# A change to a kernel

A Trainium2 kernel in raw Bass. Each change is traced through the code before it is run; then its result is given, and at the end why.

## The inputs

From the reference program:

~~~python
D_MODEL = 1024
BATCH = 1
SEQ = 512
DEPTH = 1
DEC_BATCH = 1
DEC_SEQ = 1024
PAST_LEN = 128
RMS_EPS = 1e-6
ATT_HEADS = 4
ATT_QK_DIM = 64
ATT_V_DIM = 2 * ATT_QK_DIM
ATT_WIDTH = ATT_HEADS * ATT_V_DIM
ROPE_DIM = ATT_QK_DIM // 4
ROPE_THETA = 500000.0
Q_BLOCK = 128
SSM_HEADS = 8
SSM_HEAD_DIM = 64
SSM_WIDTH = SSM_HEADS * SSM_HEAD_DIM
SSM_GROUPS = 2
SSM_STATE = 128
CONV_WIDTH = 5
CHUNK = 128
DT_MIN = 0.001
DT_MAX = 0.1
MIX_WIDTH = ATT_WIDTH + SSM_WIDTH
Q_COLS = ATT_HEADS * 2 * ATT_QK_DIM
K_COLS = ATT_HEADS * 2 * ATT_QK_DIM
V_COLS = ATT_WIDTH
Z_COLS = SSM_WIDTH
XBC_COLS = SSM_WIDTH + 2 * SSM_GROUPS * SSM_STATE
DT_COLS = 2 * SSM_HEADS
IN_COLS = Q_COLS + K_COLS + V_COLS + Z_COLS + XBC_COLS + DT_COLS
IN_SPLITS = (Q_COLS, Q_COLS + K_COLS, Q_COLS + K_COLS + V_COLS,
             Q_COLS + K_COLS + V_COLS + Z_COLS,
             Q_COLS + K_COLS + V_COLS + Z_COLS + XBC_COLS)
N_EXPERTS = 16
EXPERT_FF = 1024
CAPACITY_FACTOR = 2
~~~

The reference program's inputs, by name, type and shape:

~~~text
x_prompt: float32 [1, 512, 1024]
x_sample: float32 [1, 1024, 1024]
norm1_g: float32 [1, 1024]
w_in: float32 [1, 1024, 3088]
lam_qk: float32 [1, 4, 64]
attn_sub_g: float32 [1, 128]
conv_w: float32 [1, 5, 1024]
conv_b: float32 [1, 1024]
dt_bias: float32 [1, 2, 8]
a_log: float32 [1, 2, 8]
d_skip: float32 [1, 8]
ssm_norm_g: float32 [1, 512]
w_out: float32 [1, 1024, 1024]
norm2_g: float32 [1, 1024]
w_router: float32 [1, 1024, 16]
w_gate: float32 [1, 16, 1024, 1024]
w_up: float32 [1, 16, 1024, 1024]
w_down: float32 [1, 16, 1024, 1024]
final_g: float32 [1024]
~~~

## The kernel

This version passes the check below. Parts that the changes do not touch are left out, as marked.

~~~python
from contextlib import ExitStack
import concourse.bass as bass
from concourse import mybir
ALU = mybir.AluOpType
ACT = mybir.ActivationFunctionType
AX = mybir.AxisListType
F32 = mybir.dt.float32
F32R = mybir.dt.float32r
BF16 = mybir.dt.bfloat16
U32 = mybir.dt.uint32
P = 128
D = 1024
KT = D // P
CW = 256
BLK = 512
TPB = BLK // P
EPS = 1e-6
LAM_INIT = 0.2
HEADS = 4
SH = 8
NE = 16
NM = 25
NCH = 13
NR = 13
SEQS = [(0, 8, (0, 1), 128), (8, 4, (2,), 64)]
NT = 12
FIRST_CHUNK = {0: 0, 1: 13, 2: 30}
FIRST_OUT_CHUNK = (26, 43)
MOE_CHUNK = 47
ECH = 12
TILES = 20
TOK = 192
PAR = {}
# ... lines 34 to 38 left out
NPAR = _at
CST = {n: (i * P, i * P + P) for i, n in enumerate(("ident", "cum_f", "cum_b", "neg_f", "neg_b", "rot", "ones"))}
NCST = P * len(CST)
class Order:
    def __init__(self, engine, sem):
        self.engine, self.sem, self.n = engine, sem, 0
    def step(self, ins):
        self.n += 1
        ins.then_inc(self.sem, 1)
    def wait(self):
        self.engine.wait_ge(self.sem, self.n)
    def link(self, ins):
        self.step(ins)
        self.wait()
def hybrid_encoder(nc, x, w_in, w_out, w_moe, params, consts, rope, gains, y):
    ctx = ExitStack()
    KB = 1024
    base = 16640
    def at(name, kb, shape, dt=F32):
        return nc.alloc_sbuf_tensor_at(name, shape, dt, offset=base + int(kb * KB) // 32 * 32)
    def sem(name):
        return ctx.enter_context(nc.semaphore(name))
    with ctx:
# ... lines 62 to 69 left out
        LX = 1028
        xbc = at("xbc", 128, [P, 8, LX])
        S0 = 160.25
# ... lines 73 to 106 left out
        xe_s = at("xe_s", 48, [P, D])
        xe_p = at("xe_p", 52, [P, D])
        xT = at("xT", 56, [P, KT, 2 * TOK], F32R)
        hid = at("hid", 68, [P, KT, 2 * TOK], F32R)
# ... lines 111 to 115 left out
        ye_p = at("ye_p", 92, [64, D])
        tp = at("tp", 96, [64, 2, 2 * CW])
# ... lines 118 to 120 left out
        old = (MOE_CHUNK % 2, 1 - MOE_CHUNK % 2)
        moe_raw = [wraw[:, old[0], :], wraw[:, old[1], :], wraw_x[:, 0, :], wraw_x[:, 1, :]]
        moe_hi = [whi[:, old[0]], whi[:, old[1]], whi_x[:, 0], whi_x[:, 1]]
        moe_lo = [wlo[:, old[0]], wlo[:, old[1]], wlo_x[:, 0], wlo_x[:, 1]]
        down_hi, down_lo = (whi, whi_x), (wlo, wlo_x)
        moe_src = [8 + old[j - 8] if j in (8, 9) else j for j in range(ECH)]
        yin = at("yin", 100, [P, 4, D])
        yout = at("yout", 116, [P, 3, D])
        gain = at("gain", 184.5, [P, D])
        junk = at("junk", 188.5, [P, D], BF16)
        osq = at("osq", 188.5, [P, 512])
        cst = at("cst", 190.5, [P, NCST])
        par = at("par", 194, [P, NPAR])
        o = 194 + NPAR * 4 / KB + 0.1
        small = at("small", o, [P, 8, NT])
# ... lines 136 to 146 left out
        gate_s = at("gate_s", o + 2.4, [P, NE])
        gate_p = at("gate_p", o + 2.5, [64, NE])
        idx_s = at("idx_s", o + 2.6, [P, NE], U32)
        idx_p = at("idx_p", o + 2.7, [64, NE], U32)
        gcur_s = at("gcur_s", o + 2.8, [P, 1])
        gcur_p = at("gcur_p", o + 2.85, [64, 1])
        gi_s = at("gi_s", o + 2.9, [P, 1], U32)
        gi_p = at("gi_p", o + 2.95, [64, 1], U32)
        si_s = at("si_s", o + 3.0, [P, 1], U32)
        si_p = at("si_p", o + 3.05, [64, 1], U32)
        pmark2 = at("pmark2", o + 3.3, [1, 8])
        pmark = at("pmark", o + 3.2, [1, 8])
        mark = at("mark", o + 3.1, [1, 16])
        mark2 = at("mark2", o + 4.7, [1, 16])
        psum = ctx.enter_context(nc.psum_tensor("psum", [P, 8 * 512], F32))
        pb = [psum[:, i * 512:(i + 1) * 512] for i in range(8)]
        z_dram = nc.dram_tensor("z_scratch", (3, P, 4, BLK), F32).ap()
        h2_dram = nc.dram_tensor("h2_scratch", (NT * P, D), F32).ap()
        acc_dram = nc.dram_tensor("acc_scratch", (NT * P, D), F32).ap()
        def c(name):
            a, b = CST[name]
            return cst[:, a:b]
        def p_(name, i=None, n=None):
            a, b = PAR[name]
            return par[:, a:b] if i is None else par[:, a + i:a + i + (n or 1)]
        ident = c("ident")
        cst_in, par_in = sem("cst_in"), sem("par_in")
        gain_in = sem("gain_in")
# ... lines 175 to 179 left out
        w_hi_done, w_lo_done = sem("w_hi_done"), sem("w_lo_done")
# ... lines 181 to 217 left out
        xs_in, xp_in = sem("xs_in"), sem("xp_in")
        xturn, xhi_done, xlo_done = sem("xturn"), sem("xhi_done"), sem("xlo_done")
        tile_done, red_done, silu_done, hm_done = sem("tile_done"), sem("red_done"), sem("silu_done"), sem("hm_done")
        hhi_done, hlo_done = sem("hhi_done"), sem("hlo_done")
        ys_done, tp_done, yp_done = sem("ys_done"), sem("tp_done"), sem("yp_done")
        sc_s, sc_p = sem("sc_s"), sem("sc_p")
        y_in = [sem(f"y_in{i}") for i in range(4)]
        fss, fms, frms, fy = sem("fss"), sem("fms"), sem("frms"), sem("fy")
        y_out = [sem(f"y_out{i}") for i in range(3)]
        half_added, adds_done, scattered = sem("half_added"), sem("adds_done"), sem("scattered")
        block = ctx.enter_context(nc.Block())
        def block_tile(b):
            return {0: 0, 1: TPB, 2: 0}[b]
        def chunk_used(eng, g):
            if g < 0:
                return
            for s in (1, 0):
                if g >= FIRST_OUT_CHUNK[s] and (s == 1 or g < FIRST_CHUNK[2]):
                    nt = SEQS[s][1]
                    done = 4 * SEQS[0][1] if s else 0
                    eng.wait_ge(op_done, done + nt * (g - FIRST_OUT_CHUNK[s] + 1))
                    return
            b = max(b for b in range(3) if g >= FIRST_CHUNK[b])
            eng.wait_ge(col_done, NM * b + min(2 * (g - FIRST_CHUNK[b] + 1), NM))
        def turn_bank(t, q):
            return pb[(6, 4)[t % 2] + q]
        def down_banks(half):
            return (pb[4], pb[5]) if half == 0 else (pb[2], pb[3])
        def turned(kk):
            return pb[6 + kk % 2].rearrange("p (k n) -> p k n", k=2)[:, :, 0:TOK]
        def used(j):
            return 2 * (j + 1) if j < 8 else 16 + 2 * ((j - 8) // 2 + 1)
        def row_bank(n):
            return pb[(2, 3, 6, 7)[n % 4]]
        Q_PIECES = ((0, 0), (0, 1), (1, 1), (1, 0))
        def q_pieces(u):
            return (Q_PIECES[0:1], Q_PIECES[1:2], Q_PIECES[2:4], ())[u % 4]
        def k_pieces(u, nt):
            return [c_ for c_ in range(2) if u % nt == nt // 2 - 2 + c_]
        def phase(eng, n, but=None):
            for s in (phase_act, phase_dve, phase_pool):
                if s is not but:
                    eng.wait_ge(s, n)
        @block.sync
        def _(sp):
            sp.dma_start(cst[:, :], consts).then_inc(cst_in, 16)
            sp.dma_start(par[:, :], params).then_inc(par_in, 16)
            def load(g, src):
                if g >= 2:
                    sp.wait_ge(w_lo_done, g - 1)
                sp.dma_start(wraw[:, g % 2, :], src).then_inc(raw_in[g % 2], 16)
            sp.wait_ge(xin_in[1], 16)
            for s, (_, _, blocks, _) in enumerate(SEQS):
                for b in blocks:
                    for j in range(NCH):
                        load(FIRST_CHUNK[b] + j, w_in[j])
                for j in range(4):
                    load(FIRST_OUT_CHUNK[s] + j, w_out[j])
            load(MOE_CHUNK, w_moe[0])
            load(MOE_CHUNK + 1, w_moe[1])
            phase(sp, 13)
            for i in (2, 3):
                sp.dma_start(moe_raw[i], w_moe[i]).then_inc(moe_raw_in[i][0], 16)
            def load_moe(e, j):
                sp.wait_ge(w_lo_done, e * ECH + (MOE_CHUNK + j + 1))
                i = ECH * ((j + 4) // ECH) + moe_src[(j + 4) % ECH]
                sp.dma_start(moe_raw[j % 4], w_moe[bass.ds(e * ECH + i, 1), :, :].rearrange("a p n -> (a p) n")
                             ).then_inc(moe_raw_in[j % 4][0], 16)
            with sp.Fori(0, NE - 1) as e:
                for j in range(ECH):
                    load_moe(e, j)
            for j in range(ECH - 4):
                sp.wait_ge(w_lo_done, (NE - 1) * ECH + MOE_CHUNK + j + 1)
                sp.dma_start(moe_raw[j % 4], w_moe[(NE - 1) * ECH + moe_src[j + 4]]).then_inc(moe_raw_in[j % 4][0], 16)
            sp.wait_ge(sc_s, 16 * NE)
            sp.wait_ge(sc_p, 16 * NE)
            for t in range(NT + 3):
                if t < NT:
                    if t >= 4:
                        sp.wait_ge(fy, t - 3)
                    sp.dma_start(yin[:, t % 4, :], acc_dram[t * P:(t + 1) * P, :]).then_inc(y_in[t % 4], 16)
                if t >= 3:
                    i = t - 3
                    sp.wait_ge(fy, i + 1)
                    sp.dma_start(y[i * P:(i + 1) * P, :], yout[:, i % 3, :]).then_inc(y_out[i % 3], 16)
            for i in range(3):
                sp.wait_ge(y_out[i], 16 * (NT // 3))
        @block.gpsimd
        def _(pool):
            own = Order(pool, own_pool)
            def load_tile(t):
                if t >= 2:
                    pool.wait_ge(h_turned, 2 * (t - 1))
                pool.dma_start(xin[:, t % 2, :], x[t * P:(t + 1) * P, :]).then_inc(xin_in[t % 2], 16)
            load_tile(0)
            load_tile(1)
            pool.dma_start(gain[:, :], gains[0]).then_inc(gain_in, 16)
            for s, (t0, nt, blocks, cap) in enumerate(SEQS):
                ph = 7 * s
                L = nt * P
# ... lines 318 to 444 left out
            phase(pool, 14, phase_pool)
            def gather(e1, first=False):
                if not first:
                    pool.wait_ge(adds_done, e1 * 2 - 1)
                pool.wait_ge(idx_ready, e1 + 1)
                pool.tensor_tensor(pmark[:, 0:1], pmark[:, 1:2], pmark[:, 2:3], ALU.add).then_inc(adds_done, 1)
                pool.indirect_dma_start(out=xe_s[:, :], out_offset=None, in_=h2_dram,
                                        in_offset=bass.IndirectOffsetOnAxis(ap=gi_s[:, 0:1], axis=0)
                                        ).then_inc(xs_in, 16)
                pool.indirect_dma_start(out=xe_p[0:64, :], out_offset=None, in_=h2_dram,
                                        in_offset=bass.IndirectOffsetOnAxis(ap=gi_p[:, 0:1], axis=0)
                                        ).then_inc(xp_in, 16)
            def expert(e, last):
                if not last:
                    pool.wait_ge(xturn, (e + 1) * 4)
                    gather(e + 1)
                pool.wait_ge(cur_ready, e + 1)
                pool.wait_ge(ys_done, e * 2 + 3)
                pool.wait_ge(yp_done, e * 2 + 2)
                pool.wait_ge(adds_done, e * 2 + (1 if last else 2))
                pool.tensor_tensor(pmark[:, 0:1], pmark[:, 1:2], pmark[:, 2:3], ALU.add).then_inc(adds_done, 1)
                pool.indirect_dma_start(out=acc_dram, in_=ye_s[:, :], in_offset=None, compute_op=ALU.add,
                                        out_offset=bass.IndirectOffsetOnAxis(ap=si_s[:, 0:1], axis=0)
                                        ).then_inc(sc_s, 16)
                pool.indirect_dma_start(out=acc_dram, in_=ye_p[:, :], in_offset=None, compute_op=ALU.add,
                                        out_offset=bass.IndirectOffsetOnAxis(ap=si_p[:, 0:1], axis=0)
                                        ).then_inc(sc_p, 16)
                pool.wait_ge(sc_s, e * 16 + 16)
                pool.wait_ge(sc_p, e * 16 + 16)
                pool.wait_ge(scattered, e + 1)
                pool.tensor_tensor(pmark[:, 3:4], pmark[:, 1:2], pmark[:, 2:3], ALU.add).then_inc(scattered, 1)
            pool.memset(pmark[:, :], 0.0).then_inc(own_pool, 1)
            pool.memset(pmark2[:, :], 0.0).then_inc(scattered, 1)
            own.n += 1
            own.wait()
            gather(0, True)
            pool.dma_start(gain[:, :], gains[2]).then_inc(gain_in, 16)
            with pool.Fori(0, NE - 1) as e:
                expert(e, False)
            expert(NE - 1, True)
        @block.scalar
        def _(act):
            own = Order(act, own_act)
            tables = []
            def split(g):
                act.wait_ge(raw_in[g % 2], 16 * (g // 2 + 1))
                chunk_used(act, g - 2)
                act.activation(whi[:, g % 2, :, :], wraw[:, g % 2, :].rearrange("p (k n) -> p k n", k=KT), ACT.Copy
                               ).then_inc(w_hi_done, 1)
            def rms(t):
                act.wait_ge(xin_in[t % 2], 16 * (t // 2 + 1))
                act.activation(junk[:, :], xin[:, t % 2, :], ACT.Square, accum_out=small[:, 0, t:t + 1]
                               ).then_inc(ss_done, 1)
                act.wait_ge(ms_done, t + 1)
                act.activation(small[:, 2, t:t + 1], small[:, 1, t:t + 1], ACT.Sqrt).then_inc(rms_done, 1)
# ... lines 500 to 506 left out
            def end():
                act.activation(mark[0:1, 4:5], mark[0:1, 5:6], ACT.Copy).then_inc(phase_act, 1)
            def use_table(function):
                tables.append(function)
                act.activation(mark2[0:1, len(tables):len(tables) + 1], mark2[0:1, 0:1], function)
# ... lines 512 to 529 left out
            for s, (t0, nt, blocks, cap) in enumerate(SEQS):
                ph = 7 * s
                L = nt * P
# ... lines 533 to 592 left out
                for u in range(4 * nt + 2):
                    U = 4 * t0 + u
# ... lines 595 to 604 left out
                    if u >= 2:
                        w = u - 2
                        W = 4 * t0 + w
# ... lines 608 to 728 left out
                end()
            phase(act, 14, phase_act)
            def turned_out(n, pairs):
                for kk in pairs:
                    act.wait_ge(xturn, n * 4 + kk + 1)
                    act.activation(xT[:, 2 * kk:2 * kk + 2, 0:TOK], turned(kk), ACT.Copy).then_inc(xhi_done, 1)
            def expert(e, last):
                act.activation(mark2[0:1, 15:16], mark2[0:1, 0:1], ACT.Silu)
                for j in range(ECH):
                    if not (last and j >= ECH - 2):
                        i = j + 2
                        landed, before = moe_raw_in[i % 4]
                        act.wait_ge(landed, e * (16 * ECH // 4) + 16 * (before + i // 4 + 1))
                        act.wait_ge(tile_done, e * TILES + 2 + (used(j - 2) if j >= 2 else 0))
                        act.activation(moe_hi[i % 4], moe_raw[i % 4].rearrange("p (k n) -> p k n", k=KT), ACT.Copy
                                       ).then_inc(w_hi_done, 1)
                    if j < 8 and j % 2:
                        for ft in range(2):
                            act.wait_ge(red_done, e * 16 + 4 + 2 * (j - 1) + ft + 1)
                            act.wait_ge(hm_done, e * 8 + 2 + j - 1)
                            act.activation(sg[:, ft, :], gr[:, ft, :], ACT.Silu).then_inc(silu_done, 1)
                    if j in (2, 4, 6, 7):
                        f0 = j - 2 if j < 7 else 6
                        for ft in range(2):
                            act.wait_ge(hm_done, e * 8 + 2 + f0 + ft + 1)
                            act.activation(hid[:, f0 + ft, 0:TOK], hm[:, ft, :], ACT.Copy).then_inc(hhi_done, 1)
                    if j == 7 and not last:
                        turned_out(e + 1, (0, 1))
                    if j in (9, 11):
                        half = (j - 9) // 2
                        bank_s, bank_p = down_banks(half)
                        act.wait_ge(tile_done, e * TILES + 2 + used(j))
                        if half == 0:
                            act.wait_ge(cur_ready, e + 1)
                        act.activation(tp[:, half, :], bank_p[64:P, :], ACT.Copy).then_inc(tp_done, 1)
                        act.activation(ye_s[:, half * BLK:(half + 1) * BLK], bank_s, ACT.Copy,
                                       scale=gcur_s[:, 0:1]).then_inc(ys_done, 1)
                    if j == 9 and not last:
                        turned_out(e + 1, (2, 3))
            split(MOE_CHUNK + 1)
            turned_out(0, range(4))
            with act.Fori(0, NE - 1) as e:
                expert(e, False)
            expert(NE - 1, True)
            use_table(ACT.Sqrt)
            for t in range(NT + 1):
                if t < NT:
                    act.wait_ge(y_in[t % 4], 16 * (t // 4 + 1))
                    if t:
                        act.wait_ge(fss, t)
                    act.activation(junk[:, :], yin[:, t % 4, :], ACT.Square, accum_out=small[:, 0, t:t + 1]
                                   ).then_inc(fss, 1)
                if t >= 1:
                    act.wait_ge(fms, t)
                    act.activation(small[:, 2, t - 1:t], small[:, 1, t - 1:t], ACT.Sqrt).then_inc(frms, 1)
        @block.vector
        def _(dve):
            own = Order(dve, own_dve)
            tt, ts, stt = dve.tensor_tensor, dve.tensor_scalar, dve.scalar_tensor_tensor
            def split(g):
                dve.wait_ge(w_hi_done, g + 1)
                tt(wlo[:, g % 2, :, :], wraw[:, g % 2, :].rearrange("p (k n) -> p k n", k=KT),
                   whi[:, g % 2, :, :].bitcast(F32), ALU.subtract).then_inc(w_lo_done, 1)
            def end():
                dve.memset(mark[0:1, 8:9], 0.0).then_inc(phase_dve, 1)
            def normed(t):
                dve.wait_ge(ss_done, t + 1)
                ts(small[:, 1, t:t + 1], small[:, 0, t:t + 1], 1.0 / D, EPS, ALU.mult, ALU.add).then_inc(ms_done, 1)
                dve.wait_ge(rms_done, t + 1)
                own.link(dve.reciprocal(small[:, 3, t:t + 1], small[:, 2, t:t + 1]))
                stt(out=xin[:, t % 2, :], in0=xin[:, t % 2, :], scalar=small[:, 3, t:t + 1], in1=gain[:, :],
                    op0=ALU.mult, op1=ALU.mult).then_inc(hn_done, 1)
            def tokens_lo(t):
                for q in range(2):
                    dve.wait_ge(ht_hi_done, 2 * t + q + 1)
                    at_ = (slice(None), slice(4 * q, 4 * q + 4), slice(t % TPB * P, t % TPB * P + P))
                    tt(ht_lo[at_], turn_bank(t, q).rearrange("p (k n) -> p k n", k=4),
                       ht_hi[at_].bitcast(F32), ALU.subtract).then_inc(ht_lo_done, 1)
            def choose(s, n):
                L, o_ = SEQS[s][1] * P, 128 * s + 8 * n
                tv, ti = topv[:, o_:o_ + 8], topi[:, o_:o_ + 8]
                own.link(dve.max(tv, affT[:, 0:L]))
                own.link(dve.max_index(ti, tv, affT[:, 0:L]))
                own.link(dve.match_replace(affT[:, 0:L], tv, affT[:, 0:L], -1.0))
            def chosen(s):
                cols = slice(128 * s, 128 * s + SEQS[s][3])
                own.link(dve.tensor_copy(topf[:, cols], topi[:, cols]))
                own.link(ts(topf[:, cols], topf[:, cols], float(SEQS[s][0] * P), None, ALU.add))
# ... lines 817 to 832 left out
            for s, (t0, nt, blocks, cap) in enumerate(SEQS):
                ph = 7 * s
                L = nt * P
# ... lines 836 to 904 left out
                W = 16 * nt
                sl = slice(0, W)
                def rep(ap):
                    return ap.unsqueeze(1).to_broadcast([P, nt, 16])
                def grid(i):
                    return dts[:, i, sl].rearrange("p (t n) -> p t n", n=16)
# ... lines 911 to 929 left out
                def weights(w):
                    W = 4 * t0 + w
# ... lines 932 to 956 left out
                for u in range(4 * nt + 2):
                    U = 4 * t0 + u
# ... lines 959 to 1142 left out
            def next_indices(e1):
                dve.tensor_copy(gi_s[:, :], idx_s[:, bass.ds(e1, 1)])
                dve.tensor_copy(gi_p[:, :], idx_p[:, bass.ds(e1, 1)]).then_inc(idx_ready, 1)
            def turned_out(n, pairs):
                for kk in pairs:
                    dve.wait_ge(xhi_done, n * 4 + kk + 1)
                    tt(xT[:, 2 * kk:2 * kk + 2, TOK:2 * TOK],
                       turned(kk), xT[:, 2 * kk:2 * kk + 2, 0:TOK].bitcast(F32), ALU.subtract).then_inc(xlo_done, 1)
            def expert(e, last):
                for j in range(ECH):
                    if j == 0 and not last:
                        dve.wait_ge(xs_in, e * 16 + 16)
                        dve.wait_ge(xp_in, e * 16 + 16)
                        next_indices(e + 1)
                    if j == 7:
                        dve.wait_ge(scattered, e + 1)
                        dve.wait_ge(ys_done, e * 2 + 1)
                        dve.tensor_copy(gcur_s[:, :], gate_s[:, bass.ds(e, 1)])
                        dve.tensor_copy(gcur_p[:, :], gate_p[:, bass.ds(e, 1)])
                        dve.tensor_copy(si_s[:, :], idx_s[:, bass.ds(e, 1)])
                        dve.tensor_copy(si_p[:, :], idx_p[:, bass.ds(e, 1)]).then_inc(cur_ready, 1)
                    if not (last and j >= ECH - 2):
                        i = j + 2
                        dve.wait_ge(w_hi_done, e * ECH + MOE_CHUNK + i + 1)
                        tt(moe_lo[i % 4], moe_raw[i % 4].rearrange("p (k n) -> p k n", k=KT),
                           moe_hi[i % 4].bitcast(F32), ALU.subtract).then_inc(w_lo_done, 1)
                    if j < 8:
                        for ft in range(2):
                            dve.wait_ge(tile_done, e * TILES + 2 + 2 * j + ft + 1)
                            dve.tensor_reduce((ur if j % 2 else gr)[:, ft, :],
                                              pb[2 * (j % 2) + ft][:, 0:2 * TOK].rearrange("p (a n) -> p n a", a=2),
                                              AX.X, ALU.add).then_inc(red_done, 1)
                    if j < 8 and j % 2:
                        for ft in range(2):
                            dve.wait_ge(silu_done, e * 8 + (j - 1) + ft + 1)
                            dve.wait_ge(red_done, e * 16 + 4 + 2 * j + ft + 1)
                            if j > 1:
                                dve.wait_ge(hlo_done, e * 8 + (j - 3) + ft + 1)
                            tt(hm[:, ft, :], sg[:, ft, :], ur[:, ft, :], ALU.mult).then_inc(hm_done, 1)
                    if j in (2, 4, 6, 7):
                        for ft in range(2):
                            f = (j - 2 if j < 7 else 6) + ft
                            dve.wait_ge(hhi_done, e * 8 + f + 1)
                            tt(hid[:, f, 256:384], hm[:, ft, 0:P], hid[:, f, 0:P].bitcast(F32), ALU.subtract)
                            tt(hid[:, f, 192:256], hm[:, ft, P:TOK], hid[:, f, P:TOK].bitcast(F32), ALU.subtract
                               ).then_inc(hlo_done, 1)
                    if j == 7 and not last:
                        turned_out(e + 1, (0, 1))
                    if j in (9, 11):
                        half = (j - 9) // 2
                        dve.wait_ge(tp_done, e * 2 + half + 1)
                        a = ye_p[:, half * BLK:(half + 1) * BLK]
                        tt(a, down_banks(half)[1][0:64, :], tp[:, half, :], ALU.add).then_inc(half_added, 1)
                        dve.wait_ge(half_added, e * 2 + half + 2)
                        ts(a, a, gcur_p[:, 0:1], None, ALU.mult).then_inc(yp_done, 1)
                    if j == 9 and not last:
                        turned_out(e + 1, (2, 3))
            next_indices(0)
            split(MOE_CHUNK + 1)
            turned_out(0, range(4))
            with dve.Fori(0, NE - 1) as e:
                expert(e, False)
            expert(NE - 1, True)
            dve.wait_ge(gain_in, 16 * 4)
            for i in range(NT + 1):
                if i < NT:
                    dve.wait_ge(fss, i + 1)
                    ts(small[:, 1, i:i + 1], small[:, 0, i:i + 1], 1.0 / D, EPS, ALU.mult, ALU.add).then_inc(fms, 1)
                if i >= 1:
                    t = i - 1
                    dve.wait_ge(frms, t + 1)
                    own.link(dve.reciprocal(small[:, 3, t:t + 1], small[:, 2, t:t + 1]))
                    if t >= 3:
                        dve.wait_ge(y_out[t % 3], 16 * (t // 3))
                    stt(out=yout[:, t % 3, :], in0=yin[:, t % 4, :], scalar=small[:, 3, t:t + 1], in1=gain[:, :],
                        op0=ALU.mult, op1=ALU.mult).then_inc(fy, 1)
        @block.tensor
        def _(pe):
            mm = pe.matmul
            pe.wait_ge(cst_in, 16)
            pe.wait_ge(par_in, 16)
            def split3(out, wh, wl, xh, xl, first, final, **kw):
                mm(out, wh, xh, start=first, stop=False, **kw)
                mm(out, wh, xl, start=False, stop=False, **kw)
                return mm(out, wl, xh, start=False, stop=final, **kw)
# ... lines 1228 to 1239 left out
            for s, (t0, nt, blocks, cap) in enumerate(SEQS):
                ph = 7 * s
                L = nt * P
# ... lines 1243 to 1293 left out
                for u in range(4 * nt + 3):
                    U = 4 * t0 + u
# ... lines 1296 to 1496 left out
            def turn(n, pairs):
                pe.wait_ge(xs_in, n * 16 + 16)
                pe.wait_ge(xp_in, n * 16 + 16)
                for kk in pairs:
                    if kk >= 2:
                        pe.wait_ge(xlo_done, n * 4 + kk - 1)
                    for i in range(2):
                        k = 2 * kk + i
                        bank = pb[6 + kk % 2]
                        pe.transpose(bank[:, 2 * i * P:(2 * i + 1) * P], xe_s[:, k * P:(k + 1) * P], ident)
                        last = pe.transpose(bank[:, (2 * i + 1) * P:(2 * i + 2) * P], xe_p[:, k * P:(k + 1) * P],
                                            ident)
                    last.then_inc(xturn, 1)
            def expert(e, last_one):
                pe.wait_ge(xlo_done, e * 4 + 4)
                for j in range(8):
                    hi, lo = moe_hi[j % 4], moe_lo[j % 4]
                    pe.wait_ge(w_lo_done, e * ECH + MOE_CHUNK + j + 1)
                    if j == 1:
                        pe.wait_ge(ys_done, e * 2 + 1)
                        pe.wait_ge(half_added, e * 2 + 1)
                    for ft in range(2):
                        q = 2 * j + ft
                        pe.wait_ge(red_done, e * 16 + q + 1)
                        bank = pb[2 * (j % 2) + ft]
                        cols = slice(ft * P, (ft + 1) * P)
                        for k in range(KT):
                            mm(bank[:, 0:2 * TOK], hi[:, k, cols], xT[:, k, :], start=(k == 0), stop=False)
                            last = mm(bank[:, 0:TOK], lo[:, k, cols], xT[:, k, 0:TOK], start=False,
                                      stop=(k == KT - 1))
                        last.then_inc(tile_done, 1)
                if not last_one:
                    turn(e + 1, (0, 1))
                pe.wait_ge(hlo_done, e * 8 + 6)
                pe.wait_ge(red_done, e * 16 + 20)
                for half in range(2):
                    hi, lo = down_hi[half], down_lo[half]
                    bank_s, bank_p = down_banks(half)
                    pe.wait_ge(w_lo_done, e * ECH + MOE_CHUNK + 10 + 2 * half)
                    for k in range(KT):
                        if half == 0 and k == 6:
                            pe.wait_ge(hlo_done, e * 8 + 8)
                        last = split3(bank_s, hid[:, k, 0:P], hid[:, k, 256:384], hi[:, :, k, :], lo[:, :, k, :],
                                      k == 0, k == KT - 1)
                    last.then_inc(tile_done, 1)
                    for k in range(KT):
                        mm(bank_p, hid[:, k, P:256], hi[:, :, k, :], start=(k == 0), stop=False)
                        last = mm(bank_p, hid[:, k, P:256], lo[:, :, k, :], start=False, stop=(k == KT - 1))
                    last.then_inc(tile_done, 1)
                    if half == 0 and not last_one:
                        turn(e + 1, (2, 3))
            turn(0, range(4))
            with pe.Fori(0, NE - 1) as e:
                expert(e, False)
            expert(NE - 1, True)
def _chunks(w, cols):
    import numpy as np
    return np.stack([np.ascontiguousarray(w[:, c0:c0 + 256].reshape(8, 128, 256).transpose(1, 0, 2)).reshape(128, 2048)
                     for c0 in cols])
def _shape_constants():
    import numpy as np
# ... lines 1558 to 1566 left out
    for half in (0, 64):
# ... lines 1568 to 1577 left out
def kernel(x_prompt, x_sample, norm1_g, w_in, lam_qk, attn_sub_g, conv_w, conv_b, dt_bias, a_log, d_skip, ssm_norm_g,
# ... lines 1579 to 1583 left out
    A = np.asarray
# ... lines 1585 to 1588 left out
    cols = [0, 256, 512, 768]
# ... lines 1590 to 1606 left out
    args = [nc.dram_tensor(k, a.shape, _mybir.dt.from_np(a.dtype), kind="ExternalInput").ap()
            for k, a in arrays.items()]
    args.append(nc.dram_tensor("y", x.shape, _mybir.dt.float32, kind="ExternalOutput").ap())
# ... lines 1610 to 1614 left out
~~~

## The check

Each version is built for the chip and then run in the instruction-level simulator with its race detector on. The run must end, and the outputs must be finite and agree with the reference within bounds. A version can fail by a data race, a semaphore race, a deadlock, NaN or inf, wrong values, a read of memory that it has not written, or a refusal by the build. The simulator fills memory that was never written with NaN and refuses most reads of bytes that still belong to an earlier tile.

## Change 1, to the kernel above

~~~diff
--- before.py
+++ after.py
@@ -124,8 +124,9 @@
         moe_lo = [wlo[:, old[0]], wlo[:, old[1]], wlo_x[:, 0], wlo_x[:, 1]]
         down_hi, down_lo = (whi, whi_x), (wlo, wlo_x)
         moe_src = [8 + old[j - 8] if j in (8, 9) else j for j in range(ECH)]
-        yin = at("yin", 100, [P, 4, D])
-        yout = at("yout", 116, [P, 3, D])
+        fin = at("fin", 100, [P, 7, D])
+        fix_s = at("fix_s", S0 + 16, [P, D])
+        fix_p = at("fix_p", S0 + 20, [64, D])
         gain = at("gain", 184.5, [P, D])
         junk = at("junk", 188.5, [P, D], BF16)
         osq = at("osq", 188.5, [P, 512])
@@ -158,6 +159,8 @@
         pmark = at("pmark", o + 3.2, [1, 8])
         mark = at("mark", o + 3.1, [1, 16])
         mark2 = at("mark2", o + 4.7, [1, 16])
+        fi_s = at("fi_s", o + 4.8, [P, 1], U32)
+        fi_p = at("fi_p", o + 4.85, [64, 1], U32)
         psum = ctx.enter_context(nc.psum_tensor("psum", [P, 8 * 512], F32))
         pb = [psum[:, i * 512:(i + 1) * 512] for i in range(8)]
         z_dram = nc.dram_tensor("z_scratch", (3, P, 4, BLK), F32).ap()
@@ -221,9 +224,13 @@
         hhi_done, hlo_done = sem("hhi_done"), sem("hlo_done")
         ys_done, tp_done, yp_done = sem("ys_done"), sem("tp_done"), sem("yp_done")
         sc_s, sc_p = sem("sc_s"), sem("sc_p")
-        y_in = [sem(f"y_in{i}") for i in range(4)]
+        y_in = [sem(f"y_in{i}") for i in range(6)]
         fss, fms, frms, fy = sem("fss"), sem("fms"), sem("frms"), sem("fy")
-        y_out = [sem(f"y_out{i}") for i in range(3)]
+        y_out = [sem(f"y_out{i}") for i in range(6)]
+        fix_in, fixed, fix_out = sem("fix_in"), sem("fixed"), sem("fix_out")
+        end_in, end_s, end_p, end_done, end_out = (sem("end_in"), sem("end_s"), sem("end_p"), sem("end_done"),
+                                                   sem("end_out"))
+        fix_index = sem("fix_index")
         half_added, adds_done, scattered = sem("half_added"), sem("adds_done"), sem("scattered")
         block = ctx.enter_context(nc.Block())
         def block_tile(b):
@@ -249,6 +256,12 @@
             return 2 * (j + 1) if j < 8 else 16 + 2 * ((j - 8) // 2 + 1)
         def row_bank(n):
             return pb[(2, 3, 6, 7)[n % 4]]
+        def final_tile(t):
+            if t < 7:
+                return fin[:, t, :]
+            return moe_raw[(t - 7) // 2][:, D * ((t - 7) % 2):D * ((t - 7) % 2 + 1)]
+        def chunk_split(eng, e, j):
+            eng.wait_ge(w_lo_done, e * ECH + MOE_CHUNK + j + 1)
         Q_PIECES = ((0, 0), (0, 1), (1, 1), (1, 0))
         def q_pieces(u):
             return (Q_PIECES[0:1], Q_PIECES[1:2], Q_PIECES[2:4], ())[u % 4]
@@ -289,19 +302,6 @@
             for j in range(ECH - 4):
                 sp.wait_ge(w_lo_done, (NE - 1) * ECH + MOE_CHUNK + j + 1)
                 sp.dma_start(moe_raw[j % 4], w_moe[(NE - 1) * ECH + moe_src[j + 4]]).then_inc(moe_raw_in[j % 4][0], 16)
-            sp.wait_ge(sc_s, 16 * NE)
-            sp.wait_ge(sc_p, 16 * NE)
-            for t in range(NT + 3):
-                if t < NT:
-                    if t >= 4:
-                        sp.wait_ge(fy, t - 3)
-                    sp.dma_start(yin[:, t % 4, :], acc_dram[t * P:(t + 1) * P, :]).then_inc(y_in[t % 4], 16)
-                if t >= 3:
-                    i = t - 3
-                    sp.wait_ge(fy, i + 1)
-                    sp.dma_start(y[i * P:(i + 1) * P, :], yout[:, i % 3, :]).then_inc(y_out[i % 3], 16)
-            for i in range(3):
-                sp.wait_ge(y_out[i], 16 * (NT // 3))
         @block.gpsimd
         def _(pool):
             own = Order(pool, own_pool)
@@ -454,14 +454,25 @@
                 pool.indirect_dma_start(out=xe_p[0:64, :], out_offset=None, in_=h2_dram,
                                         in_offset=bass.IndirectOffsetOnAxis(ap=gi_p[:, 0:1], axis=0)
                                         ).then_inc(xp_in, 16)
-            def expert(e, last):
-                if not last:
-                    pool.wait_ge(xturn, (e + 1) * 4)
-                    gather(e + 1)
+            def load_final(t):
+                if t >= 6:
+                    pool.wait_ge(fss, t - 5 + (2 if t >= 13 else 0))
+                pool.dma_start(final_tile(t), acc_dram[t * P:(t + 1) * P, :]).then_inc(y_in[t % 6], 16)
+            def store_final(t):
+                pool.wait_ge(fy, t + 1)
+                if t >= 6:
+                    pool.wait_ge(y_out[t % 6], 16)
+                pool.dma_start(y[t * P:(t + 1) * P, :], final_tile(t)).then_inc(y_out[t % 6], 16)
+            def expert(e, loads=()):
+                pool.wait_ge(xturn, (e + 1) * 4)
+                gather(e + 1)
+                for t, j in enumerate(loads):
+                    chunk_split(pool, e, j)
+                    load_final(t)
                 pool.wait_ge(cur_ready, e + 1)
                 pool.wait_ge(ys_done, e * 2 + 3)
                 pool.wait_ge(yp_done, e * 2 + 2)
-                pool.wait_ge(adds_done, e * 2 + (1 if last else 2))
+                pool.wait_ge(adds_done, e * 2 + 2)
                 pool.tensor_tensor(pmark[:, 0:1], pmark[:, 1:2], pmark[:, 2:3], ALU.add).then_inc(adds_done, 1)
                 pool.indirect_dma_start(out=acc_dram, in_=ye_s[:, :], in_offset=None, compute_op=ALU.add,
                                         out_offset=bass.IndirectOffsetOnAxis(ap=si_s[:, 0:1], axis=0)
@@ -479,9 +490,50 @@
             own.wait()
             gather(0, True)
             pool.dma_start(gain[:, :], gains[2]).then_inc(gain_in, 16)
-            with pool.Fori(0, NE - 1) as e:
-                expert(e, False)
-            expert(NE - 1, True)
+            with pool.Fori(0, NE - 2) as e:
+                expert(e)
+            expert(NE - 2, (5, 6, 7, 9, 10, 11, 11))
+            last = NE - 1
+            def rows_at(ap):
+                return bass.IndirectOffsetOnAxis(ap=ap[:, 0:1], axis=0)
+            pool.indirect_dma_start(out=fix_s[:, :], out_offset=None, in_=acc_dram, in_offset=rows_at(si_s)
+                                    ).then_inc(fix_in, 16)
+            pool.indirect_dma_start(out=fix_p[:, :], out_offset=None, in_=acc_dram, in_offset=rows_at(si_p)
+                                    ).then_inc(fix_in, 16)
+            pool.wait_ge(xturn, 4 * NE)
+            pool.indirect_dma_start(out=xe_s[:, :], out_offset=None, in_=acc_dram, in_offset=rows_at(gi_s)
+                                    ).then_inc(end_in, 16)
+            pool.indirect_dma_start(out=xe_p[0:64, :], out_offset=None, in_=acc_dram, in_offset=rows_at(gi_p)
+                                    ).then_inc(end_in, 16)
+            for t in range(4):
+                store_final(t)
+            chunk_split(pool, last, 8)
+            load_final(7)
+            load_final(8)
+            store_final(4)
+            chunk_split(pool, last, 9)
+            load_final(9)
+            load_final(10)
+            store_final(5)
+            chunk_split(pool, last, 10)
+            load_final(11)
+            for t in range(6, NT):
+                store_final(t)
+            for i in range(6):
+                pool.wait_ge(y_out[i], 32)
+            pool.wait_ge(fixed, 2)
+            pool.indirect_dma_start(out=y, in_=fix_s[:, :], in_offset=None, out_offset=rows_at(fi_s)
+                                    ).then_inc(fix_out, 16)
+            pool.indirect_dma_start(out=y, in_=fix_p[:, :], in_offset=None, out_offset=rows_at(fi_p)
+                                    ).then_inc(fix_out, 16)
+            pool.wait_ge(fix_out, 32)
+            pool.wait_ge(end_done, 1)
+            pool.indirect_dma_start(out=y, in_=xe_p[0:64, :], in_offset=None, out_offset=rows_at(gi_p)
+                                    ).then_inc(end_out, 16)
+            pool.wait_ge(end_done, 2)
+            pool.indirect_dma_start(out=y, in_=xe_s[:, :], in_offset=None, out_offset=rows_at(gi_s)
+                                    ).then_inc(end_out, 16)
+            pool.wait_ge(end_out, 32)
         @block.scalar
         def _(act):
             own = Order(act, own_act)
@@ -732,7 +784,33 @@
                 for kk in pairs:
                     act.wait_ge(xturn, n * 4 + kk + 1)
                     act.activation(xT[:, 2 * kk:2 * kk + 2, 0:TOK], turned(kk), ACT.Copy).then_inc(xhi_done, 1)
-            def expert(e, last):
+            squares_at = {(NE - 2, 7): (0,), (NE - 2, 8): (1,), (NE - 2, 9): (2,), (NE - 2, 11): (3,),
+                          (NE - 1, 0): (4, 5), (NE - 1, 1): (6,), (NE - 1, 6): (12,), (NE - 1, 7): (13,),
+                          (NE - 1, 8): (7, 8), (NE - 1, 9): (9, 10)}
+            squared = []
+            def final_square(n):
+                if n < NT:
+                    act.wait_ge(y_in[n % 6], 16 * (n // 6 + 1))
+                    src, out = final_tile(n), small[:, 0, n:n + 1]
+                elif n < 14:
+                    act.wait_ge(fix_in, 32)
+                    src, out = ((fix_s[:, :], small[:, 4, 0:1]), (fix_p[:, :], small[0:64, 4, 1:2]))[n - 12]
+                else:
+                    half, i = (0, 0, 1, 1)[n - 14], (0, 1, 1, 0)[n - 14]
+                    cols = slice(half * BLK, (half + 1) * BLK)
+                    act.wait_ge((end_s, end_p)[i], half + 1)
+                    src, out = ((xe_s[:, cols], small[:, 4, 2 + half:3 + half]),
+                                (xe_p[0:64, cols], small[0:64, 4, 4 + half:5 + half]))[i]
+                if squared:
+                    act.wait_ge(fss, len(squared))
+                squared.append(n)
+                shape = src.shape
+                act.activation(junk[0:shape[0], 0:shape[1]], src, ACT.Square, accum_out=out).then_inc(fss, 1)
+            def end_roots(n):
+                act.wait_ge(fms, 3 + n)
+                rows, col = ((slice(0, 64), 5), (slice(0, P), 3))[n]
+                act.activation(small[rows, 6, col:col + 1], small[rows, 5, col:col + 1], ACT.Sqrt).then_inc(frms, 1)
+            def expert(e, last, unrolled=True):
                 act.activation(mark2[0:1, 15:16], mark2[0:1, 0:1], ACT.Silu)
                 for j in range(ECH):
                     if not (last and j >= ECH - 2):
@@ -754,7 +832,30 @@
                             act.activation(hid[:, f0 + ft, 0:TOK], hm[:, ft, :], ACT.Copy).then_inc(hhi_done, 1)
                     if j == 7 and not last:
                         turned_out(e + 1, (0, 1))
-                    if j in (9, 11):
+                    for n in squares_at.get((e, j), ()) if unrolled else ():
+                        final_square(n)
+                    if unrolled and (e, j) == (NE - 1, 2):
+                        act.wait_ge(fms, 1)
+                        act.activation(small[:, 2, 0:7], small[:, 1, 0:7], ACT.Sqrt).then_inc(frms, 1)
+                        act.activation(mark2[0:1, 14:15], mark2[0:1, 0:1], ACT.Silu)
+                    if last and j == 8:
+                        act.activation(mark2[0:1, 13:14], mark2[0:1, 0:1], ACT.Sqrt)
+                    if j in (9, 11) and last:
+                        half = (j - 9) // 2
+                        act.wait_ge(tile_done, e * TILES + 2 + 16 + (2 if half == 0 else 3))
+                        act.activation(tp[:, half, :], down_banks(half)[1][64:P, :], ACT.Copy).then_inc(tp_done, 1)
+                        for n in ((14, 15, 11), (16, 17))[half]:
+                            if n == 17:
+                                end_roots(0)
+                            final_square(n)
+                        if half == 0:
+                            act.wait_ge(fms, 2)
+                            act.activation(small[:, 2, 7:NT], small[:, 1, 7:NT], ACT.Sqrt).then_inc(frms, 1)
+                            act.activation(small[:, 6, 0:1], small[:, 5, 0:1], ACT.Sqrt).then_inc(frms, 1)
+                            act.activation(small[0:64, 6, 1:2], small[0:64, 5, 1:2], ACT.Sqrt).then_inc(frms, 1)
+                        else:
+                            end_roots(1)
+                    elif j in (9, 11):
                         half = (j - 9) // 2
                         bank_s, bank_p = down_banks(half)
                         act.wait_ge(tile_done, e * TILES + 2 + used(j))
@@ -767,20 +868,10 @@
                         turned_out(e + 1, (2, 3))
             split(MOE_CHUNK + 1)
             turned_out(0, range(4))
-            with act.Fori(0, NE - 1) as e:
-                expert(e, False)
+            with act.Fori(0, NE - 2) as e:
+                expert(e, False, False)
+            expert(NE - 2, False)
             expert(NE - 1, True)
-            use_table(ACT.Sqrt)
-            for t in range(NT + 1):
-                if t < NT:
-                    act.wait_ge(y_in[t % 4], 16 * (t // 4 + 1))
-                    if t:
-                        act.wait_ge(fss, t)
-                    act.activation(junk[:, :], yin[:, t % 4, :], ACT.Square, accum_out=small[:, 0, t:t + 1]
-                                   ).then_inc(fss, 1)
-                if t >= 1:
-                    act.wait_ge(fms, t)
-                    act.activation(small[:, 2, t - 1:t], small[:, 1, t - 1:t], ACT.Sqrt).then_inc(frms, 1)
         @block.vector
         def _(dve):
             own = Order(dve, own_dve)
@@ -1154,7 +1245,11 @@
                         dve.wait_ge(xs_in, e * 16 + 16)
                         dve.wait_ge(xp_in, e * 16 + 16)
                         next_indices(e + 1)
-                    if j == 7:
+                    if j == 7 and last:
+                        dve.wait_ge(ys_done, e * 2 + 1)
+                        dve.tensor_copy(gcur_s[:, :], gate_s[:, e:e + 1])
+                        own.link(dve.tensor_copy(gcur_p[:, :], gate_p[:, e:e + 1]))
+                    elif j == 7:
                         dve.wait_ge(scattered, e + 1)
                         dve.wait_ge(ys_done, e * 2 + 1)
                         dve.tensor_copy(gcur_s[:, :], gate_s[:, bass.ds(e, 1)])
@@ -1188,7 +1283,49 @@
                                ).then_inc(hlo_done, 1)
                     if j == 7 and not last:
                         turned_out(e + 1, (0, 1))
-                    if j in (9, 11):
+                    if last and j == 2:
+                        dve.wait_ge(fss, 7)
+                        ts(small[:, 1, 0:7], small[:, 0, 0:7], 1.0 / D, EPS, ALU.mult, ALU.add).then_inc(fms, 1)
+                    if last and j == 3:
+                        dve.tensor_copy(fi_s[:, :], idx_s[:, NE - 2:NE - 1])
+                        own.link(dve.tensor_copy(fi_p[:, :], idx_p[:, NE - 2:NE - 1]))
+                        dve.wait_ge(frms, 1)
+                        own.link(dve.reciprocal(small[:, 3, 0:7], small[:, 2, 0:7]))
+                    if last and 3 <= j < 9:
+                        for t in (j - 3,) if j < 8 else (5, 6):
+                            final_norm(t)
+                    if j in (9, 11) and last:
+                        half = (j - 9) // 2
+                        for i in (0, 1) if half == 0 else (1, 0):
+                            end_half(e, half, i)
+                        if half == 0:
+                            dve.wait_ge(fss, 16)
+                            own.step(ts(small[:, 5, 2:3], small[:, 4, 2:3], 1.0 / D, EPS, ALU.mult, ALU.add))
+                            own.step(ts(small[0:64, 5, 4:5], small[0:64, 4, 4:5], 1.0 / D, EPS, ALU.mult, ALU.add))
+                            ts(small[:, 5, 0:1], small[:, 4, 0:1], 1.0 / D, EPS, ALU.mult, ALU.add)
+                            ts(small[0:64, 5, 1:2], small[0:64, 4, 1:2], 1.0 / D, EPS, ALU.mult, ALU.add)
+                            dve.wait_ge(fss, 14 + 2 + 1)
+                            ts(small[:, 1, 7:NT], small[:, 0, 7:NT], 1.0 / D, EPS, ALU.mult, ALU.add).then_inc(fms, 1)
+                            dve.wait_ge(frms, 4)
+                            own.step(dve.reciprocal(small[:, 3, 7:NT], small[:, 2, 7:NT]))
+                            own.step(dve.reciprocal(small[:, 7, 0:1], small[:, 6, 0:1]))
+                            own.link(dve.reciprocal(small[0:64, 7, 1:2], small[0:64, 6, 1:2]))
+                            for t in range(7, NT):
+                                final_norm(t)
+                            for rows, a, col in ((P, fix_s, 0), (64, fix_p, 1)):
+                                stt(out=a[:, :], in0=a[:, :], scalar=small[0:rows, 7, col:col + 1],
+                                    in1=gain[0:rows, :], op0=ALU.mult, op1=ALU.mult).then_inc(fixed, 1)
+                        else:
+                            for n, (rows, a, col) in enumerate(((64, xe_p, 5), (P, xe_s, 3))):
+                                dve.wait_ge(fss, 18 + n)
+                                stt(out=small[0:rows, 5, col:col + 1], in0=small[0:rows, 4, col:col + 1],
+                                    scalar=1.0 / D, in1=small[0:rows, 5, col - 1:col], op0=ALU.mult, op1=ALU.add
+                                    ).then_inc(fms, 1)
+                                dve.wait_ge(frms, 5 + n)
+                                own.link(dve.reciprocal(small[0:rows, 7, col:col + 1], small[0:rows, 6, col:col + 1]))
+                                stt(out=a[0:rows, :], in0=a[0:rows, :], scalar=small[0:rows, 7, col:col + 1],
+                                    in1=gain[0:rows, :], op0=ALU.mult, op1=ALU.mult).then_inc(end_done, 1)
+                    elif j in (9, 11):
                         half = (j - 9) // 2
                         dve.wait_ge(tp_done, e * 2 + half + 1)
                         a = ye_p[:, half * BLK:(half + 1) * BLK]
@@ -1197,25 +1334,30 @@
                         ts(a, a, gcur_p[:, 0:1], None, ALU.mult).then_inc(yp_done, 1)
                     if j == 9 and not last:
                         turned_out(e + 1, (2, 3))
+            def final_norm(t):
+                stt(out=final_tile(t), in0=final_tile(t), scalar=small[:, 3, t:t + 1], in1=gain[:, :],
+                    op0=ALU.mult, op1=ALU.mult).then_inc(fy, 1)
+            def end_half(e, half, i):
+                bank_s, bank_p = down_banks(half)
+                cols = slice(half * BLK, (half + 1) * BLK)
+                dve.wait_ge(end_in, 32)
+                if i == 0:
+                    dve.wait_ge(tile_done, e * TILES + 2 + 16 + (1 if half == 0 else 4))
+                    stt(out=xe_s[:, cols], in0=bank_s, scalar=gcur_s[:, 0:1], in1=xe_s[:, cols],
+                        op0=ALU.mult, op1=ALU.add).then_inc(end_s, 1)
+                else:
+                    dve.wait_ge(tp_done, e * 2 + half + 1)
+                    own.link(tt(ye_p[:, cols], bank_p[0:64, :], tp[:, half, :], ALU.add))
+                    stt(out=xe_p[0:64, cols], in0=ye_p[:, cols], scalar=gcur_p[:, 0:1], in1=xe_p[0:64, cols],
+                        op0=ALU.mult, op1=ALU.add).then_inc(end_p, 1)
             next_indices(0)
             split(MOE_CHUNK + 1)
             turned_out(0, range(4))
-            with dve.Fori(0, NE - 1) as e:
+            with dve.Fori(0, NE - 2) as e:
                 expert(e, False)
+            dve.wait_ge(gain_in, 16 * 4)
+            expert(NE - 2, False)
             expert(NE - 1, True)
-            dve.wait_ge(gain_in, 16 * 4)
-            for i in range(NT + 1):
-                if i < NT:
-                    dve.wait_ge(fss, i + 1)
-                    ts(small[:, 1, i:i + 1], small[:, 0, i:i + 1], 1.0 / D, EPS, ALU.mult, ALU.add).then_inc(fms, 1)
-                if i >= 1:
-                    t = i - 1
-                    dve.wait_ge(frms, t + 1)
-                    own.link(dve.reciprocal(small[:, 3, t:t + 1], small[:, 2, t:t + 1]))
-                    if t >= 3:
-                        dve.wait_ge(y_out[t % 3], 16 * (t // 3))
-                    stt(out=yout[:, t % 3, :], in0=yin[:, t % 4, :], scalar=small[:, 3, t:t + 1], in1=gain[:, :],
-                        op0=ALU.mult, op1=ALU.mult).then_inc(fy, 1)
         @block.tensor
         def _(pe):
             mm = pe.matmul
@@ -1533,21 +1675,30 @@
                     hi, lo = down_hi[half], down_lo[half]
                     bank_s, bank_p = down_banks(half)
                     pe.wait_ge(w_lo_done, e * ECH + MOE_CHUNK + 10 + 2 * half)
-                    for k in range(KT):
-                        if half == 0 and k == 6:
-                            pe.wait_ge(hlo_done, e * 8 + 8)
-                        last = split3(bank_s, hid[:, k, 0:P], hid[:, k, 256:384], hi[:, :, k, :], lo[:, :, k, :],
-                                      k == 0, k == KT - 1)
-                    last.then_inc(tile_done, 1)
-                    for k in range(KT):
-                        mm(bank_p, hid[:, k, P:256], hi[:, :, k, :], start=(k == 0), stop=False)
-                        last = mm(bank_p, hid[:, k, P:256], lo[:, :, k, :], start=False, stop=(k == KT - 1))
-                    last.then_inc(tile_done, 1)
+                    def down_sample():
+                        for k in range(KT):
+                            if half == 0 and k == 6:
+                                pe.wait_ge(hlo_done, e * 8 + 8)
+                            last = split3(bank_s, hid[:, k, 0:P], hid[:, k, 256:384], hi[:, :, k, :], lo[:, :, k, :],
+                                          k == 0, k == KT - 1)
+                        last.then_inc(tile_done, 1)
+                    def down_prompt():
+                        for k in range(KT):
+                            mm(bank_p, hid[:, k, P:256], hi[:, :, k, :], start=(k == 0), stop=False)
+                            last = mm(bank_p, hid[:, k, P:256], lo[:, :, k, :], start=False, stop=(k == KT - 1))
+                        last.then_inc(tile_done, 1)
+                    if last_one and half:
+                        down_prompt()
+                        down_sample()
+                    else:
+                        down_sample()
+                        down_prompt()
                     if half == 0 and not last_one:
                         turn(e + 1, (2, 3))
             turn(0, range(4))
-            with pe.Fori(0, NE - 1) as e:
+            with pe.Fori(0, NE - 2) as e:
                 expert(e, False)
+            expert(NE - 2, False)
             expert(NE - 1, True)
 def _chunks(w, cols):
     import numpy as np
~~~

### Trace

1. Hunks in order.
- `fin` [P,7,D] at 100 replaces `yin` and `yout`. `fix_s`, `fix_p` appear at S0+16 and S0+20, and `fi_s`, `fi_p` at o+4.8 and o+4.85.
- Semaphores: `y_in` and `y_out` get six each. `fix_in`, `fixed`, `fix_out`, `end_in`, `end_s`, `end_p`, `end_done`, `end_out`, `fix_index` are new.
- Helpers `final_tile`, `chunk_split`.
- Sync: the final load and store loop goes.
- Pool: `load_final`, `store_final`; the loop is NE-2 trips, then expert 14 with seven loads. The last expert becomes gathers of accumulator rows, stores, and scatters into `y`.
- Act: `final_square`, `end_roots`, table switches, and a changed half block for the last expert.
- DVE: norms inside expert 15, `end_half`, and the `fss`, `fms`, `frms` waits.
- PE: expert 15 half 1 does the prompt before the sample.

2. Space. `fin` takes 7*4 = 28 KiB, 100 to 128, exactly the old span of `yin` and `yout`. `fix_s` spans 176.25 to 180.25 and `fix_p` 180.25 to 184.25, below `gain` at 184.5. `mark2` ends 64 bytes after o+4.7, before o+4.8. Which buffers share 100 to 128 or 176.25 to 184.25 during the experts lies in left-out lines, as do `wraw_x` and its companions, so no claim is made there.

3. Do the loads in expert 14 proceed? Pool waits `w_lo_done` for j = 5,6,7,9,10,11,11 and loads tiles 0 to 6. Tile 6 waits `fss` >= 1, posted by square 0 at act's j=7, which needs only `y_in[0]`. No cycle.

4. Do those loads race with expert 14's scatter into `acc_dram`? The scatter waits `ys_done, e*2+3`. Act posts that at j=11, after squares 0 to 3, so tiles 0 to 3 have landed. Tiles 4 to 6 are squared only in expert 15, at j=0 and 1. Between their loads and the accumulate scatter on the same Pool queue no semaphore stands. The Trainium skill (DMA: Bandwidth & Descriptors) says nothing orders DMAs across the 16 engines, and a semaphore is the ordering to rely on. The affected rows are rewritten later through `fix_s` and `fix_p`, so the values would recover. The access pair stays open as a possible DRAM race; whether the detector treats reads followed by a write on one queue as ordered is not shown.

5. Index buffers. Pool's fix gathers read `si_s`, which the last expert no longer rewrites: the `j == 7 and last` branch writes only `gcur`. `gi_s` holds expert 15's indices from `next_indices(15)`. `fi_s` is written at j=3 of the last expert, before `fixed` is posted. The gather into `xe_s` follows `xturn` >= 64, after PE's last transpose. These hold.

6. Raw buffers reused. `load_final(7)` and `load_final(8)` go into `moe_raw[0]` after chunk 8's `w_lo_done`, and the low split follows the high one. Tiles 9 and 10 follow chunk 9, tile 11 follows chunk 10. No later weights are loaded there, since sync's tail stops at chunk 11, in `moe_raw[3]`. Closed.

7. `y_in` counts: tile 7 is the second use of `y_in[1]`, and act waits 16*(7//6+1) = 32. `load_final(7)` waits `fss` >= 2, after square 1. Closed.

8. Now `fss`, counted by hand. Its start is zero: the old code waited `fss, t` before square t and `fss, i + 1` in DVE, and the new `act.wait_ge(fss, len(squared))` agrees. Increments in act's program order:
- expert 14: squares 0,1,2,3 bring it to 4.
- expert 15, j=0: 4,5 to 6. j=1: 6 to 7.
- j=6: 12 to 8. j=7: 13 to 9.
- j=8: 7,8 to 11. j=9: 9,10 to 13.
- half 0 block, `(14, 15, 11)`: to 14, 15, 16.
- half 1 block, `(16, 17)`: to 17 and 18.
The looped experts pass `unrolled` False and add nothing. The total is 18.

9. DVE's first wait, `fss, 7` at j=2, matches square 6. Act then waits `fms, 1`, which is posted there, and posts `frms` 1. DVE's reciprocal at j=3 waits for that. Closed.

10. Can half 0 of expert 15 be reached? Act at j=9 waits for the PE's tile count, copies `tp`, and posts `tp_done`. DVE's `end_half(e, 0, 0)` needs `end_in` 32, which Pool issued early, and posts `end_s` 1. `end_half(e, 0, 1)` needs `tp_done` and posts `end_p` 1. Act's squares 14 and 15 wait for these. Square 11 needs `y_in[5]` at 32: Pool issues load 11 after `store_final(5)`, which needs `fy` 6, posted at DVE's j=8. So `fss` reaches 16.

11. What follows in DVE: `dve.wait_ge(fss, 16)` passes. Four `ts` run, then `dve.wait_ge(fss, 14 + 2 + 1)`, that is 17. Only after it comes the `ts` on `small[:, 1, 7:NT]` with `.then_inc(fms, 1)`, the second `fms`.

12. What follows in act: after square 11, half 0 runs `act.wait_ge(fms, 2)` before the three roots. Increment 17 of `fss` is square 16, in the j=11 block behind this wait in the same in-order stream. It also waits `end_s` >= 2, which DVE posts in its own j=11. So act needs `fms` 2 from DVE, and DVE needs `fss` 17 from act. Neither can move.

13. Could another increment supply the missing one? Every `fss` in the printed new code is in `final_square`. A hidden early increment would have made the old DVE read a sum of squares before it was written. The later waits are off in the same way: `fss, 18 + n` asks for 19 at n=1, against 18 squares in all. At n=0 it asks for 18 while act sits in `end_roots(0)` on `fms` 3 with only 17 done. The half 0 pair is met first.

14. The rest. `frms` goes 1, 4, 5, 6 and DVE waits 1, 4, 5+n, matching. In half 1 PE posts the prompt first: act waits count 3 of the down tiles and DVE waits 4, matching. Pool would block in `store_final(7)`, as `fy` stays at 7. `y_out` waits of 32 match two stores per semaphore.

15. Weighing. The cycle between `fss` 17 and `fms` 2 holds on every schedule and stops act, DVE and Pool in expert 15. The unordered loads of tiles 4 to 6 against expert 14's scatter are earlier but only possible as a reported race. A hang is the forecast, with the data race as the alternative.

Verdict before the run: it deadlocks (chance of passing: 3 in 100).

### Result

The version failed with a data race.

~~~text
RaceCondition: Single-core race (core 0)
WRITE(acc_scratch) without proper synchronization with prior op READ(acc_scratch) that updates y_in5 to 16, but this WRITE only waited on y_in5 >= 0. Both are SDMA packets (numbered per (queue, engine) ring, over the whole run, in the order their producers registered them): prior is packets on SWDGE queue 0 (qPoolDynamic) engines 0,1,2,3,4,5,6,7,8,9,10,11,12,13,14,15 (#141 on engine 0); current is packet #143 on SWDGE queue 0 (qPoolDynamic) engine 0: one is a single packet on engine 0 and the other is sprayed over several engines, of which that one is not known to move, alone, the bytes both t [cut]
Prior Instruction I-1111 :  PL DMACopy wait:S[w_lo_done]>=227 out=[dt.float32@fin_113_set+5120:[[7168, 128], [1, 1024]]] in=[dt.float32@acc_scratch_set+655360:[[1024, 128], [1, 1024]]] queue=qPoolDynamic mode=Copy oob_is_err=True cce_op=AluOpType.bypass single_packet=False ant_dge_precooked=False  update:S[y_in5]+=16
Current Instruction I-1122 :  PL DMACopy out=[dt.float32@acc_scratch_set:[[1024, 1536], [1, 1024]]] in=[dt.float32@ye_s_107_set:[[1024, 128], [1, 1024]], dt.uint32@si_s_139_set:[[1, 128], [1, 1]], R[Pool_last_index_1120]] queue=qPoolDynamic mode=Copy oob_is_err=True cce_op=AluOpType.add single_packet=False ant_dge_precooked=False  update:S[sc_s]+=16
~~~

## Trying a fix

Step 4 found it: the message's read on y_in5 is load_final(5), the write is expert 14's ye_s scatter, which waited y_in5 >= 0. Tiles 4 to 6 need completion waits before both scatters. Steps 8 to 13 give the hidden fss deadlock; its three DVE counts are mended too.

~~~diff
--- before.py
+++ after.py
@@ -474,4 +474,6 @@
                 pool.wait_ge(yp_done, e * 2 + 2)
                 pool.wait_ge(adds_done, e * 2 + 2)
+                for t in range(4, len(loads)):
+                    pool.wait_ge(y_in[t % 6], 16 * (t // 6 + 1))
                 pool.tensor_tensor(pmark[:, 0:1], pmark[:, 1:2], pmark[:, 2:3], ALU.add).then_inc(adds_done, 1)
                 pool.indirect_dma_start(out=acc_dram, in_=ye_s[:, :], in_offset=None, compute_op=ALU.add,
@@ -1300,10 +1302,10 @@
                             end_half(e, half, i)
                         if half == 0:
-                            dve.wait_ge(fss, 16)
+                            dve.wait_ge(fss, 15)
                             own.step(ts(small[:, 5, 2:3], small[:, 4, 2:3], 1.0 / D, EPS, ALU.mult, ALU.add))
                             own.step(ts(small[0:64, 5, 4:5], small[0:64, 4, 4:5], 1.0 / D, EPS, ALU.mult, ALU.add))
                             ts(small[:, 5, 0:1], small[:, 4, 0:1], 1.0 / D, EPS, ALU.mult, ALU.add)
                             ts(small[0:64, 5, 1:2], small[0:64, 4, 1:2], 1.0 / D, EPS, ALU.mult, ALU.add)
-                            dve.wait_ge(fss, 14 + 2 + 1)
+                            dve.wait_ge(fss, 16)
                             ts(small[:, 1, 7:NT], small[:, 0, 7:NT], 1.0 / D, EPS, ALU.mult, ALU.add).then_inc(fms, 1)
                             dve.wait_ge(frms, 4)
@@ -1318,5 +1320,5 @@
                         else:
                             for n, (rows, a, col) in enumerate(((64, xe_p, 5), (P, xe_s, 3))):
-                                dve.wait_ge(fss, 18 + n)
+                                dve.wait_ge(fss, 17 + n)
                                 stt(out=small[0:rows, 5, col:col + 1], in0=small[0:rows, 4, col:col + 1],
                                     scalar=1.0 / D, in1=small[0:rows, 5, col - 1:col], op0=ALU.mult, op1=ALU.add
~~~

Pool now waits for y_in[4] and y_in[5] at 16 and y_in[0] at 32; squares 0 to 3 already cover the other tiles. Squares 14 and 15 bring fss to 15, square 11 to 16, squares 16 and 17 to 17 and 18, so every DVE wait can be met. The main risks are the unwaited pairs of scatters into y and buffers whose neighbours lie in left-out lines. Chance of passing: 73 in 100.

The patched version passed the check.

The run confirms that the patched version passes; it was not run on a chip. The added waits cure the race, and their price is that Pool holds expert 14's scatters until tiles 4 to 6 have landed. The cause speaks of "its three DVE counts": only 17 and `18 + n` were out of reach. The `fss, 16` was met, so lowering it to 15 was not needed. No run tested the count changes alone.

## Why change 1 failed

The rule comes from the Trainium skill, DMA: Bandwidth & Descriptors: nothing orders DMAs across the 16 engines, and the completion semaphore is the ordering. Only inside one ring does a later write follow an earlier read, and these packets are spread over several. The earlier kernel loaded only after `sc_s` and `sc_p` reached `16 * NE`.

On a chip the race alone should leave `y` intact (not run). A torn read can touch only expert 14's rows. Those are gathered again after the scatter's completion waits and written over through `fi_s` and `fi_p` after every tile store.

The trace in hindsight. Step 4 found the pair, tiles 4 to 6 against expert 14's scatter, and even cited the rule. It then left it open: "whether the detector treats reads followed by a write on one queue as ordered is not shown". The check fails a version for any data race, and one queue still spreads its packets over several engines, so the step should have closed as a fault. That later rewrites recover the values does not order the accesses.

Step 15 ranked the hang first because it is certain, and called the race "only possible". The missing wait stands in the code on every schedule, and the scatter belongs to expert 14, before the hang in expert 15.

The hang of steps 11 to 13 recounts correctly, but it was not run, because the race stopped the run first. The patched version lacks it: its waits ask 15 and 16 in half 0, then 17 and 18 of 18 squares. Step 12 has one false detail: square 16 has `i` = 1, so it waits for `end_p` >= 2, not `end_s` >= 2, which is the wait of square 17. DVE posts that `end_p` in its j=11 as well, so the cycle stands.

To carry over. When a change moves DRAM loads ahead of a scatter that may write the rows they read, list each load's completion semaphore and find a wait on it, direct or through another engine, before the scatter. Without a wait or an explicit drain between them, sharing a queue is not enough: only packets of the same ring are ordered, a later write after an earlier read, and a DMA's packets may be spread over several engines. Rewriting the rows later does not order the accesses either.
